# A change to a kernel

A Trainium2 kernel in raw Bass for eight cores. Each change is traced through the code before it is run; then its result is given, and at the end why.

## The inputs

From the reference program:

~~~python
D_MODEL = 1024
BATCH = 8
SEQ = 2048
DEPTH = 1
DEC_BATCH = 128
DEC_SEQ = 8
PAST_LEN = 16384
PAGE_SIZE = 128
D_CONV = D_MODEL
CONV_WIDTH = 3
POOL_WINDOWS = (2, 4, 8, 16)
N_POOL_GROUPS = len(POOL_WINDOWS)
D_POOL = D_MODEL
POOL_GROUP = D_POOL // N_POOL_GROUPS
POOL_BUF = max(POOL_WINDOWS) - 1
D_FF = 4 * D_MODEL
D_IN_ALL = 3 * D_CONV + D_POOL + 2 * D_MODEL
EPS = 1e-6
kernel_name = "gated_conv_pool_hybrid_step"
def setup_inputs(seed: int = 0) -> dict:
    key = jax.random.key(seed)
    ks = jax.random.split(key, 16)
    n = jax.random.normal
    f32 = jnp.float32
    return {
        "x_prompt": n(ks[0], (BATCH, SEQ, D_MODEL), f32),
        "x_sample": n(ks[1], (DEC_BATCH, DEC_SEQ, D_MODEL), f32),
        "state_conv": n(ks[2], (DEPTH, DEC_BATCH, CONV_WIDTH - 1, D_CONV), f32),
        "state_pool": n(ks[3], (DEPTH, DEC_BATCH, POOL_BUF, D_POOL), f32),
        "g_pre_mix": 1.0 + 0.05 * n(ks[4], (DEPTH, D_MODEL), f32),
        "w_in": n(ks[5], (DEPTH, D_MODEL, D_IN_ALL), f32) * D_MODEL ** -0.5,
        "b_gate": 0.1 * n(ks[6], (DEPTH, 2 * D_MODEL), f32),
        "w_conv": n(ks[7], (DEPTH, CONV_WIDTH, D_CONV), f32) * CONV_WIDTH ** -0.5,
        "w_out_conv": n(ks[8], (DEPTH, D_CONV, D_MODEL), f32) * D_CONV ** -0.5,
        "w_pool_group": n(ks[9], (DEPTH, N_POOL_GROUPS, POOL_GROUP, POOL_GROUP), f32) * POOL_GROUP ** -0.5,
        "pool_scale": 1.0 + 0.05 * n(ks[10], (DEPTH, D_POOL), f32),
        "w_o": n(ks[11], (DEPTH, D_MODEL, D_MODEL), f32) * D_MODEL ** -0.5,
        "g_post_mix": 1.0 + 0.05 * n(ks[12], (DEPTH, D_MODEL), f32),
        "g_pre_mlp": 1.0 + 0.05 * n(ks[13], (DEPTH, D_MODEL), f32),
        "w_up": n(ks[14], (DEPTH, D_MODEL, D_FF), f32) * D_MODEL ** -0.5,
        "w_down": n(ks[15], (DEPTH, D_FF, D_MODEL), f32) * D_FF ** -0.5,
        "g_post_mlp": 1.0 + 0.05 * n(jax.random.fold_in(key, 99), (DEPTH, D_MODEL), f32),
    }
~~~

## The kernel

This version passes the check below. Parts that the changes do not touch are left out, as marked.

~~~python
import numpy as np
from contextlib import ExitStack
import concourse.bass as bass
import concourse.mybir as mybir
from concourse.bass_utils import run_bass_kernel_spmd
F32 = mybir.dt.float32
BF16 = mybir.dt.bfloat16
ALU = mybir.AluOpType
AF = mybir.ActivationFunctionType
SZ = {F32: 4, BF16: 2}
D = 1024
KC = 8
DFF = 4096
EPS = 1e-6
NCORES = 8
POOL_W = (2, 4, 8, 16)
def _prod(xs):
    r = 1
    for x in xs:
        r *= int(x)
    return r
class _Op:
    __slots__ = ("eng", "fn", "deps", "signal", "pos", "dma", "name", "sig", "wait_val")
    def __init__(self, eng, fn, name):
        self.eng = eng
        self.fn = fn
        self.deps = set()
        self.signal = True
        self.pos = None
        self.dma = None
        self.name = name
        self.sig = None
        self.wait_val = None
class Prog:
    ENG = ("pe", "act", "dve", "pool", "sp")
    def __init__(self, nc):
        self.nc = nc
        self.engs = {"pe": nc.tensor, "act": nc.scalar, "dve": nc.vector,
                     "pool": nc.gpsimd, "sp": nc.sync}
        self.streams = {e: [] for e in self.ENG}
        self.recs = {}
        self.dma_cnt = {}
        self.out_dmas = []
# ... lines 44 to 56 left out
        def rec(base, ds):
            if not ds:
                return [(base, base + esz)]
            inner = esz + sum((c - 1) * s_ for s_, c in ds[1:])
            s0, c0 = ds[0]
            if s0 >= 2 * inner and c0 <= 32:
                out = []
                for i in range(c0):
                    out += rec(base + i * s0, ds[1:])
                return out
            return [(base, base + esz + sum((c - 1) * s_ for s_, c in ds))]
# ... lines 68 to 71 left out
    def _acc(self, op, ap, is_write):
        iv = self._iv(ap)
        if iv is None:
            return
        key, ivs, p0, p1 = iv
        if key == "PS":
            ivs = sorted({(b * 2048, b * 2048 + 2048) for lo, hi in ivs for b in range(lo // 2048, (hi - 1) // 2048 + 1)})
            p0, p1 = 0, 128
        for (lo, hi) in ivs:
            self._acc1(op, key, lo, hi, p0, p1, is_write)
    def _acc1(self, op, key, lo, hi, p0, p1, is_write):
# ... lines 83 to 99 left out
        self.recs[key] = new
    def add(self, eng, fn, reads=(), writes=(), signal=True, name="", dma=None):
        op = _Op(eng, fn, name)
        op.signal = signal
        op.dma = dma
        for ap in reads:
            if ap is not None and not isinstance(ap, (int, float)):
                self._acc(op, ap, False)
        for ap in writes:
            self._acc(op, ap, True)
        op.pos = len(self.streams[eng])
        self.streams[eng].append(op)
        return op
    def dma(self, q, out, in_, semkey, name="", is_output=False, deps=(), **kw):
        cnt = self.dma_cnt.get(semkey, 0) + 16
        self.dma_cnt[semkey] = cnt
        op = self.add(q, lambda e: e.dma_start(out=out, in_=in_, **kw), reads=[in_], writes=[out],
                      name=name, dma=(semkey, cnt))
        op.deps.update(deps)
        if is_output:
            self.out_dmas.append(op)
        return op
    def mm(self, out, lhsT, rhs, start, stop, signal=None, chain=False):
        sig = stop if signal is None else signal
        kw = dict(skip_group_check=True) if chain else {}
        return self.add("pe", lambda e: e.matmul(out, lhsT, rhs, start=start, stop=stop, **kw),
                        reads=[lhsT, rhs], writes=[out], signal=sig, name="mm")
    def tr(self, out, in_, ident, signal=True):
        return self.add("pe", lambda e: e.transpose(out, in_, ident), reads=[in_, ident], writes=[out],
                        signal=signal, name="tr")
    def act(self, out, in_, func, bias=None, scale=None, accum_out=None, name="act"):
        kw = {}
        if bias is not None:
            kw["bias"] = bias
        if scale is not None:
            kw["scale"] = scale
        if accum_out is not None:
            kw["accum_out"] = accum_out
        rd = [in_] + [x for x in (bias, scale) if x is not None and not isinstance(x, (int, float))]
        wr = [out] + ([accum_out] if accum_out is not None else [])
        return self.add("act", lambda e: e.activation(out, in_, func, **kw), reads=rd, writes=wr, name=name)
    def tt(self, eng, out, in0, in1, op, name="tt"):
        return self.add(eng, lambda e: e.tensor_tensor(out, in0, in1, op), reads=[in0, in1], writes=[out], name=name)
    def ts(self, eng, out, in0, s1, s2, op0, op1=None, name="ts"):
        rd = [in0] + [x for x in (s1, s2) if x is not None and not isinstance(x, (int, float))]
        if op1 is None:
            return self.add(eng, lambda e: e.tensor_scalar(out, in0, s1, s2, op0), reads=rd, writes=[out], name=name)
        return self.add(eng, lambda e: e.tensor_scalar(out, in0, s1, s2, op0, op1), reads=rd, writes=[out], name=name)
    def stt(self, eng, out, in0, scalar, in1, op0, op1, name="stt"):
        rd = [in0, in1] + ([scalar] if not isinstance(scalar, (int, float)) else [])
        return self.add(eng, lambda e: e.scalar_tensor_tensor(out, in0, scalar, in1, op0, op1),
                        reads=rd, writes=[out], name=name)
    def copy(self, eng, out, in_, name="copy"):
        if eng == "act":
            return self.act(out, in_, AF.Identity, name=name)
        return self.add(eng, lambda e: e.tensor_copy(out, in_), reads=[in_], writes=[out], name=name)
    def memset(self, eng, out, val, name="memset"):
        return self.add(eng, lambda e: e.memset(out, val), writes=[out], name=name)
    def emit(self, stack):
        nc = self.nc
        sems = {}
        for e in ("pe", "act", "dve", "pool"):
            sems[e] = stack.enter_context(nc.semaphore("s_" + e))
        for k in self.dma_cnt:
            sems[("dma", k)] = stack.enter_context(nc.semaphore("d_" + str(k)))
        fin = _Op("sp", None, "final")
        fin.deps = set(self.out_dmas)
# ... lines 167 to 180 left out
        for e in self.ENG:
            eng = self.engs[e]
            waited = {}
            for op in self.streams[e]:
                need = {}
                for d in op.deps:
# ... lines 187 to 189 left out
                    else:
# ... lines 191 to 194 left out
                        assert val is not None, (d.name, op.name)
                    if waited.get(key, 0) >= val:
                        continue
                    if need.get(key, 0) < val:
# ... lines 199 to 206 left out
                        ins.then_inc(sems[("dma", op.dma[0])], 16)
# ... lines 208 to 224 left out
T = 2176
NP = 2048
NT = 17
TGS = [(0, 512, "p"), (512, 512, "p"), (1024, 512, "p"), (1536, 512, "p"), (2048, 128, "s")]
HTG = [(0, 1), (2, 3, 4)]
HBASE = [0, 1024]
NSEQ = 16
O_H = 0
O_A = 34816
O_PL = O_A + 18432
O_T = O_PL + 9216
O_SPT = O_T + 24832
O_M = O_SPT + 7680
O_S = O_M + 18432
AR_BYTES = 210112
NCH = 33
O_W = 138432
LOW = 8
O_WPG = O_W + NCH * 2048
class Weights:
    def __init__(self, steps, loads):
        first, last = {}, {}
        for s, st in enumerate(steps):
            for key in st["w"]:
                first.setdefault(key, s)
                last[key] = s
        busy = [len(steps)] * LOW + [-1] * (NCH - LOW)
        self.window = {}
        self.at = {}
        for key in sorted(first, key=lambda k: first[k]):
            n, early = loads[key]["n"], loads[key].get("early", -1)
            best = None
            at = loads[key].get("at")
            for c in range(0, NCH - n + 1) if at is None else (at,):
                cand = (max(busy[c:c + n]), c)
# ... lines 260 to 263 left out
            self.window[key] = c
            self.at.setdefault(max(when + 1, early, 0), []).append((first[key], key))
            for i in range(c, c + n):
                busy[i] = last[key]
        for s in self.at:
            self.at[s].sort(key=lambda x: x[0])
def build_program():
    nc = bass.Bass("TRN2", target_bir_lowering=False)
    P = Prog(nc)
    def din(name, shape):
        return nc.dram_tensor(name, list(shape), F32, kind="ExternalInput").ap()
    def dout(name, shape):
        return nc.dram_tensor(name, list(shape), F32, kind="ExternalOutput").ap()
    x_p = din("x_p", [NP, D])
    x_s = din("x_s", [128, D])
    st_conv = din("st_conv", [128, KC, 32])
    st_pool = din("st_pool", [128, KC, 240])
    consts = din("consts", [128, 64])
    g_post_mix = din("g_post_mix", [D])
    g_pre_mlp = din("g_pre_mlp", [D])
    g_post_mlp = din("g_post_mlp", [D])
    w_a = din("w_a", [8, 128, 3, 1024])
    w_u = din("w_u", [4, 128, 2, 1024])
    w_m = din("w_m", [8, 128, 3, 1024])
    w_pg = din("w_pg", [128, 2048])
    w_o = din("w_o", [2, 128, 4096])
    w_up3 = din("w_up3", [8, 128, 3072])
    w_up1 = din("w_up1", [8, 128, 1024])
    w_dn = din("w_dn", [4, 4, 128, 2048])
    y_p = dout("y_p", [NP, D])
    y_s = dout("y_s", [128, D])
# ... lines 295 to 298 left out
    x1_d = nc.dram_tensor("x1_d", [NT, 128, D], F32, kind="Internal").ap()
    def xsrc(i):
        return x_p[i * 128:(i + 1) * 128, :] if i < 16 else x_s[:, :]
    def ydst(i):
        return y_p[i * 128:(i + 1) * 128, :] if i < 16 else y_s[:, :]
    stack = ExitStack()
    with stack:
        sb = lambda name, shape, dt: stack.enter_context(nc.sbuf_tensor(name, shape, dt))
        AR = sb("AR", [128, AR_BYTES // 2], BF16)
        IDB = sb("IDB", [128, 128], BF16)
        CS = sb("CS", [128, 72], F32)
        STT_ = sb("STAT", [128, 64], F32)
        ZO = sb("ZO", [128, KC, 2], F32)
        UO = sb("UO", [128, KC, 15], F32)
        SCT = sb("SCT", [128, KC, 32], F32)
        FAC = sb("FAC", [128, 5, 16], F32)
        PS = stack.enter_context(nc.psum_tensor("PS", [128, 8, 512], F32))
        def arv(off, dt, shape):
            return _view(AR, off, dt, shape)
        HH = [arv(O_H, BF16, [KC, 1024]), arv(O_H + 16384, BF16, [KC, 1152])]
        WPG = arv(O_WPG, BF16, [4, 2, 256])
        def hk(k, a, b):
            hf = 0 if a < 1024 else 1
            return HH[hf][:, k, a - HBASE[hf]:b - HBASE[hf]]
        def h_tile(i):
            hf = 0 if i < 8 else 1
            l = i * 128 - HBASE[hf]
            return HH[hf][:, :, l:l + 128]
# ... lines 327 to 330 left out
        def cs(col, n=1):
            return CS[:, col:col + n]
        stat_ctr = [0]
        def stat():
            i = stat_ctr[0] % 63
            stat_ctr[0] += 1
            return STT_[:, i:i + 1]
        clock = [0]
        bank_used = [0] * 8
        def touch(b):
            clock[0] += 1
            bank_used[b] = clock[0]
        def bank():
            b = min((i for i in range(8) if i not in held), key=lambda i: bank_used[i])
            touch(b)
            return b
        held = set()
        def grab():
            b = bank()
            held.add(b)
            return b
        def drop(b):
            held.discard(b)
            touch(b)
        def bank2():
            b = min(range(0, 8, 2), key=lambda i: max(bank_used[i], bank_used[i + 1]))
            touch(b)
            touch(b + 1)
            return b
        def pair(b):
            return bass.AP(PS, b * 512, [[4096, 128], [1, D]])
        ctr = {}
        def rot(key, n):
            i = ctr.get(key, 0) % n
            ctr[key] = ctr.get(key, 0) + 1
            return i
        def rstd_from(ss):
            P.act(ss, ss, AF.Sqrt, bias=cs(C_EPS), scale=1.0 / D, name="sqrt")
            P.add("dve", lambda e: e.reciprocal(ss, ss), reads=[ss], writes=[ss], name="rstd")
            return ss
        def bcast(v):
            return bass.AP(v.tensor, 0, [[0, 128], [1, D]])
        steps = []
        loads = {}
        def step(w, fn):
            steps.append({"w": w, "f": fn})
        XS = [arv(O_M + i * 4096, F32, [D]) for i in range(11)]
        Z = [arv(O_T + i * 4112, F32, [1028]) for i in range(2)]
        ZX = arv(O_SPT, F32, [1028])
        ZSX = [arv(O_T + 8224 + i * 640, F32, [16, 10]) for i in range(2)]
        XV = [arv(O_T + 9504 + i * 2048, F32, [512]) for i in range(2)]
        TCV = [arv(O_T + 13600 + i * 2048, F32, [512]) for i in range(2)]
        XN = [arv(O_T + 17696 + i * 2048, BF16, [D]) for i in range(3)]
        UC = [arv(O_T + i * 2112, F32, [527]) for i in range(3)]
        S1 = [arv(O_T + 6336 + i * 2048, F32, [512]) for i in range(2)]
        S2 = [arv(O_T + 10432 + i * 2048, F32, [512]) for i in range(2)]
        USX = [arv(O_T + 14528 + i * 1472, F32, [16, 23]) for i in range(2)]
        TMPC = arv(O_T + 17472, F32, [16])
        PB = arv(O_T + 17536, F32, [527])
        QB = arv(O_T + 19648, F32, [527])
        PSX = arv(O_T + 21760, F32, [16, 23])
        QSX = arv(O_T + 23232, F32, [16, 23])
        SPT = arv(O_SPT, F32, [KC, 240])
        o = O_S + 5376
        XR_, MT_, HN_ = [], [], []
        XR_.append([arv(o + i * 4096, F32, [D]) for i in range(3)])
        MT_.append([o + 12288, O_S])
        HN_.append([arv(o + 24576 + i * 2048, BF16, [D]) for i in range(5)])
        GPM = arv(o + 16384, F32, [D])
        GPL = arv(o + 20480, F32, [D])
        XR_.append([arv(b_, F32, [D]) for b_ in (143360, 147456, 76992, 81088, 85184, 55296)])
        MT_.append([68800, O_S])
        HN_.append([arv(b_, BF16, [D]) for b_ in (89280, 91328, 72896, 74944)])
        assert o + 24576 + 5 * 2048 <= O_W + LOW * 2048
        def chunk(key, c):
            base = O_W + (W.window[key] + c) * 2048
            return arv(base, BF16, [KC, 128])
        def block(key):
            return arv(O_W + W.window[key] * 2048, BF16, [KC, 512])
        P.dma("act", CS[:, 0:64], consts, "const")
        xload = {}
        def load_x(i, deps=()):
            xload[i] = P.dma("sp", XS[i % 11], xsrc(i), "x%d" % (i % 11), name="xload", deps=deps)
        IDF = arv(O_T + 9504, F32, [128])
        P.memset("pool", IDF, 0.0)
        P.add("pool", lambda e: e.affine_select(out=IDF, in_=IDF, compare_op=ALU.not_equal, fill=1.0, base=0,
                                                pattern=[[-1, 128]], channel_multiplier=1),
              reads=[IDF], writes=[IDF], name="ident")
        P.add("pool", lambda e: e.iota(FAC[:, 4, :], pattern=[[1, 16]], base=1, channel_multiplier=0,
                                       allow_small_or_imprecise_dtypes=True),
              writes=[FAC[:, 4, :]], name="iota")
        P.memset("dve", cs(C_EPS), EPS)
        P.act(STT_[:, 63:64], cs(C_EPS), AF.Sqrt, name="act_table_warm")
        P.copy("dve", IDB[:, :], IDF)
        def late_setup():
            for g, w in enumerate(POOL_W):
                P.ts("dve", FAC[:, g, :], FAC[:, 4, :], float(w), None, ALU.min)
                P.add("dve", lambda e, g=g: e.reciprocal(FAC[:, g, :], FAC[:, g, :]),
                      reads=[FAC[:, g, :]], writes=[FAC[:, g, :]], name="recip")
                P.ts("dve", FAC[:, g, :], FAC[:, g, :], float(w), None, ALU.mult)
                P.ts("dve", cs(C_PS + 2 * g, 2), cs(C_PS + 2 * g, 2), 1.0 / w, None, ALU.mult)
            P.dma("sp", SCT[:, :, :], st_conv, "stc", name="stload")
        def to_hT(src, i, gcol):
            b = bank()
            pb = PS[:, b, :].bitcast(BF16)
            for k in range(KC):
                P.tr(pb[:, k * 128:(k + 1) * 128], src[:, k * 128:(k + 1) * 128], IDB[:, :], signal=(k == KC - 1))
            gb = bass.AP(CS, gcol, [[72, 128], [1, KC], [0, 128]])
            P.tt("dve", h_tile(i), pb.rearrange("p (k t) -> p k t", t=128), gb, ALU.mult,
                 name="evacT")
            touch(b)
        def x_norm(i, eng="dve"):
            x = XS[i % 11]
            ss = stat()
            P.act(XN[i % 3], x, AF.Square, accum_out=ss, name="sq")
            rstd_from(ss)
            P.ts(eng, XN[i % 3], x, ss, None, ALU.mult, name="xn")
        def x_tr(i):
            to_hT(XN[i % 3], i, C_GM)
        for h in range(2):
            for j in range(8):
                if h == 0:
                    for c in range(3):
                        loads[("a", h, j, c)] = dict(n=1, early=max(0, min(j - 1, 3)) if j > 2 else 0)
                else:
                    loads[("a", h, j)] = dict(n=3)
        def a_keys(h, j):
            return [("a", h, j, c) for c in range(3)] if h == 0 else [("a", h, j)]
        def a_mm(j, tg, banks, cols=None, cset=(0, 1, 2)):
            h = 0 if tg < 2 else 1
            c0, n, kind = TGS[tg]
            lo, hi = cols or (0, n)
            for c in cset:
                wt = chunk(("a", 0, j, c), 0) if h == 0 else chunk(("a", h, j), c)
                for k in range(KC):
                    P.mm(PS[:, banks[c], lo:hi], wt[:, k, :], hk(k, c0 + lo, c0 + hi), start=(k == 0), stop=(k == KC - 1))
        def a_ew(j, tg, banks):
# ... lines 468 to 473 left out
            if kind == "p":
# ... lines 475 to 477 left out
                v = lambda ap: ap[:, 0:n]
                dst = ApT[:, j, l0:l0 + n]
                if tg == 2:
                    P.copy("act", zb[:, 0:2], ZO[:, j, :])
            else:
# ... lines 483 to 485 left out
                v = lambda ap: ap[:, 0:n].rearrange("p (s t) -> p s t", t=8)
                dst = ApT[:, j, l0:l0 + n].rearrange("p (s t) -> p s t", t=8)
                P.copy("act", zb[:, :, 0:2], SCT[:, j, :].rearrange("p (s t) -> p s t", t=2))
            P.copy("act", v(xv), v(PS[:, bxv, :]), name="xv")
            P.tt("dve", zsl(2, 2 + nn), v(PS[:, bcg, :]), v(xv), ALU.mult, name="z")
            P.act(v(tcv), zsl(0, nn), AF.Identity, scale=cs(C_WC + j), name="cv0")
            P.stt("dve", v(tcv), zsl(1, 1 + nn), cs(C_WC + 8 + j), v(tcv), ALU.mult, ALU.add, name="cv1")
# ... lines 493 to 498 left out
            elif tg in (1, 3):
                P.copy("act", ZO[:, j, :], zb[:, 1024:1026])
        def a_unit(j, tg, pre=(), post=()):
            def f():
                for fn in pre:
                    fn()
                banks = (bank(), bank(), bank())
                a_mm(j, tg, banks)
                a_ew(j, tg, banks)
                for fn in post:
                    fn()
            step(a_keys(0 if tg < 2 else 1, j), f)
        def warm(n):
            b = bank()
            wide = bass.AP(IDB, 0, [[128, 128], [0, 4], [1, 128]])
            for i in range(n):
                P.mm(PS[:, b, :].rearrange("p (a t) -> p a t", t=128), IDB[:, :], wide, start=True, stop=True,
                     signal=(i == n - 1))
        def head():
# ... lines 518 to 529 left out
            a_mm(0, 0, bk, (0, 128), (1,))
            x_tr(3)
            a_mm(0, 0, bk, (128, 256), (1,))
            a_mm(0, 0, bk, (256, 384), (1,))
# ... lines 534 to 537 left out
        def head2():
            bk = (bank(), bank(), bank())
            a_mm(1, 0, bk)
            x_norm(4, "pool")
            a_ew(1, 0, bk)
            x_norm(5, "pool")
        step(a_keys(0, 1), head2)
        def head3():
            bk = (bank(), bank(), bank())
            a_mm(2, 0, bk)
            x_tr(4)
            x_tr(5)
            x_norm(6, "pool")
            a_ew(2, 0, bk)
            x_norm(7, "pool")
        step(a_keys(0, 2), head3)
        def head4():
            bk = [(bank(), bank(), bank()) for _ in range(2)]
            for s in range(4):
                for j in range(2):
                    a_mm(j, 1, bk[j], (s * 128, s * 128 + 128))
                if s < 2:
                    x_tr(6 + s)
            for j in range(2):
                a_ew(j, 1, bk[j])
        step(a_keys(0, 0) + a_keys(0, 1), head4)
        a_unit(2, 1)
        order = [(j, tg) for j in range(3, 8) for tg in (0, 1)]
        x_at = {}
        for n_ in range(9):
            x_at[n_] = (8 + n_,)
        for n_, (j, tg) in enumerate(order):
            pre, post = [], []
            for i in x_at.get(n_, ()):
                pre.append(lambda i=i: x_norm(i))
                if i + 3 < NT:
                    pre.append(lambda i=i: load_x(i + 3))
            for i in x_at.get(n_ - 1, ()):
                post.append(lambda i=i: x_tr(i))
            if n_ == 1:
                post.append(late_setup)
            a_unit(j, tg, pre, post)
        for h in range(2):
            for g in range(4):
                loads[("u", h, g)] = dict(n=2, early=3)
            for m in range(8):
                loads[("m", h, m)] = dict(n=3, early=3)
        prev_uc = {}
        def u_unit(j, tg):
            h = 0 if tg < 2 else 1
            c0, n, kind = TGS[tg]
# ... lines 589 to 609 left out
            else:
# ... lines 611 to 614 left out
                outv = plT[:, pj, l0:l0 + n].rearrange("p (s t) -> p s t", t=8)
                P.copy("act", uc[:, :, 0:15], SPT[:, j, :].rearrange("p (s t) -> p s t", t=15))
            E = 15 + nn
            P.copy("act", sl(uc, 15, E), pu, name="u")
# ... lines 619 to 644 left out
        def m_unit(m, tg):
# ... lines 646 to 665 left out
            for b in (b1, b2, bA, bB):
                touch(b)
        def phase_b(h):
            tgs = HTG[h]
            for j in range(2):
                for tg in tgs:
                    step([("u", h, 0)], lambda j=j, tg=tg: u_unit(j, tg))
            for g in range(4):
                for mm_ in range(2):
                    m = 2 * g + mm_
                    for tg in tgs:
                        def f(m=m, tg=tg, g=g, mm_=mm_):
                            m_unit(m, tg)
                            if g < 3:
                                u_unit(2 * g + 2 + mm_, tg)
                        step([("m", h, m)] + ([("u", h, g + 1)] if g < 3 else []), f)
        for nh in range(2):
            loads[("o", nh)] = dict(n=4, at=LOW + 4 * nh)
        O_KEYS = [("o", 0), ("o", 1)]
        def s_buf(i):
            v = 0 if i < 8 else 1
            return (XR_[v][i % 3 if i < 8 else (i - 8) % 6], arv(MT_[v][i % 2], F32, [D]), arv(MT_[v][i % 2], BF16, [D]),
                    HN_[v][i % len(HN_[v])])
        def load_xr(i):
            P.dma("sp", s_buf(i)[0], xsrc(i), "xr%d" % (i % 6), name="xreload")
        s_bank = {}
        x1_store = {}
        def s_mm(i):
            l = i * 128 - HBASE[0 if i < 8 else 1]
            b2 = bank2()
            for nh in range(2):
                wo = block(("o", nh))
                for k in range(KC):
                    P.mm(PS[:, b2 + nh, :], mgT[:, k, l:l + 128], wo[:, k, :], start=(k == 0), stop=(k == KC - 1))
            s_bank[i] = b2
        def s_b1(i):
            b2 = s_bank.pop(i)
            pm = pair(b2)
            ss = stat()
            xr, mt, mtj, hn = s_buf(i)
            P.act(mtj, pm, AF.Square, accum_out=ss, name="sq_mix")
            rstd_from(ss)
            P.stt("dve", mt, pm, ss, GPM, ALU.mult, ALU.mult, name="mixn")
            touch(b2)
            touch(b2 + 1)
            P.tt("pool", xr, mt, xr, ALU.add, name="x1")
        def s_b2(i):
            x1, mt, mtj, hn = s_buf(i)
            x1_store[i] = P.dma("sp", x1_d[i, :, :], x1, "x1s%d" % (i % 6), name="x1store")
            ss = stat()
            P.act(hn, x1, AF.Square, accum_out=ss, name="sq_x1")
            rstd_from(ss)
            P.stt("dve", hn, x1, ss, GPL, ALU.mult, ALU.mult, name="hn")
            nx = i + 3 if i < 8 else i + 6
            if (i < 8 and nx < 8) or (i >= 8 and nx < NT):
                load_xr(nx)
            dst = h_tile(i)
            key = "ts%d" % (i % 6)
            cnt = P.dma_cnt[key] = P.dma_cnt.get(key, 0) + 16
            P.add("sp", lambda e: e.dma_start_transpose(out=dst, in_=hn), reads=[hn], writes=[dst], name="xpose",
                  dma=(key, cnt))
        def b0_first():
            P.dma("sp", SPT[:, :, :], st_pool, "stp", name="stload")
            P.dma("sp", GPM, bcast(g_post_mix), "gpm")
            P.dma("sp", GPL, bcast(g_pre_mlp), "gpl")
            for i in range(3):
                load_xr(i)
        n0 = len(steps)
        phase_b(0)
        f0 = steps[n0]["f"]
        steps[n0]["f"] = lambda: (b0_first(), f0())
        for j in range(8):
            for n_, tg in enumerate(HTG[1]):
                pre, post, w = [], [], a_keys(1, j)
                if n_ == 0:
                    post = [lambda j=j: s_mm(j)]
                    post += [lambda j=j: s_b1(j)]
                    w = w + O_KEYS
                elif n_ == 1:
                    post = [lambda j=j: s_b2(j)]
                a_unit(j, tg, pre, post)
                steps[-1]["w"] = w
        n1 = len(steps)
        phase_b(1)
        n_b = len(steps)
        def after(s, fn):
            f = steps[s]["f"]
            steps[s]["f"] = lambda: (f(), fn())
        def b_tail():
            b_last()
            for t in range(8, 13):
                load_xr(t)
        after(n_b - 7, b_tail)
        def b_last():
            P.dma("sp", ncp, ZO[:, :, :], "so0", is_output=True)
            P.dma("sp", npp, UO[:, :, :], "so1", is_output=True)
            P.dma("sp", ncs, SCT[:, :, :], "so2", is_output=True)
            P.dma("sp", nps, SPT[:, :, :], "so3", is_output=True)
        HT = [list(range(0, 8)), list(range(8, 16))]
        SMP = 16
        mlp_loads = {}
        def at_step(s, fn):
            mlp_loads.setdefault(s, []).append(fn)
        O_Y = 100352
        W0, W1, W2, W3 = (144576 + i * 16384 for i in range(4))
        LAY = [
            dict(ts=118784, u=[100352 + i * 2048 for i in range(9)],
                 raw=[171200 + i * 6144 for i in range(3)], a22=[189632 + i * 2048 for i in range(4)],
                 ws=[[197824 + e * 6144 + i * 2048 for i in range(3)] for e in range(2)], s1=None,
                 b=[W0, W2, W1, W3], t1=[116736 + i * 4096 for i in range(4)],
                 cr2=[133120 + i * 2048 for i in range(4)], cl2=[67584 + i * 2048 for i in range(4)]),
            dict(ts=O_Y, u=[W1 + i * 2048 for i in range(8)] + [189632],
                 raw=[W3, W3 + 6144, W0], a22=[W3 + 12288, W3 + 14336, W0 + 6144, W0 + 8192],
                 ws=[[W2 + e * 6144 + i * 2048 for i in range(3)] for e in range(2)], s1=[W0 + 10240, 191680],
# ... lines 780 to 782 left out
        GPO = arv(0, F32, [D])
        XLB = dict(enumerate((4096, 8192, 12288, 43008, 47104, 75776, 79872, 38912,
                              8192, 43008, 47104, 75776, 79872, 34816, 38912, 67584, 4096)))
        SMT = arv(12288, F32, [D])
        SA = arv(133120, BF16, [32, 128])
        JUNK = arv(141312, BF16, [D])
        hf2 = [slice(0, 512), slice(512, 1024)]
        def act_at(u, q, n=1):
            v = arv(O_A + (u // 8) * 32768 + q * 8192 + (u % 8) * 1024, BF16, [n * 512])
            return v
        def hq(half, q):
            return HH[half][:, 4 * (q // 2):4 * (q // 2) + 4, (q % 2) * 512:(q % 2) * 512 + 512]
        def ts_at(half, i):
            return arv(LAY[half]["ts"] + i * 4096, BF16, [4, 512])
        T_1, T_2, T_3, T_4 = range(4)
        def h_sums(half, which=range(4)):
            t1, t2, t3, t4 = (ts_at(half, i) for i in range(4))
            for o_, a_, b_ in [((t1, hq(half, 1), hq(half, 0)), (t2, hq(half, 3), t1),
                                (t3, hq(half, 3), hq(half, 1)), (t4, hq(half, 2), t2))[i] for i in which]:
                P.tt("dve", o_, a_, b_, ALU.subtract, name="hs")
        for n_, d_ in enumerate((6, 5, 3, 2)):
            after(n_b - d_, lambda n_=n_: h_sums(0, [n_]))
        def up_raw(half, b, i):
            L = LAY[half]
            off = L["raw"][b % 3] + i * 2048 if i < 3 else L["a22"][b % 4]
            return arv(off, BF16, [8, 128])
        def up_s(half, b, i):
            L = LAY[half]
            if i == 1:
                return up_raw(half, b, 2) if L["s1"] is None else arv(L["s1"][b % 2], BF16, [8, 128])
            return arv(L["ws"][b % 2][{2: 0, 3: 1, 4: 2}[i]], BF16, [8, 128])
        def load_up(half, b):
            L = LAY[half]
            P.dma("pool", arv(L["raw"][b % 3], BF16, [3072]), w_up3[b], "ur%d" % (b % 3), name="wload")
            P.dma("pool", arv(L["a22"][b % 4], BF16, [1024]), w_up1[b], "ua%d" % (b % 4), name="wload")
        def up_sums(half, b):
            a11, a12, a21, a22 = (up_raw(half, b, i) for i in range(4))
            s1, s2, s3, s4 = (up_s(half, b, i) for i in (1, 2, 3, 4))
            P.tt("dve", s3, a11, a21, ALU.subtract, name="ws")
            P.tt("dve", s1, a21, a22, ALU.add, name="ws")
            P.tt("dve", s2, s1, a11, ALU.subtract, name="ws")
            P.tt("dve", s4, a12, s2, ALU.subtract, name="ws")
        def up_mm(half, b, e, bk, wt, src, start):
            for k in range(4):
                P.mm(PS[:, bk, :], wt[:, 4 * e + k, :], src[:, k, :], start=(start and k == 0),
                     stop=(k == 3), chain=True)
        ub = {}
        def ubuf(half, kind, b, e):
            u = 2 * b + e
            base, n = {"p": (0, 2), "q": (2, 3), "c": (5, 2), "t": (7, 2)}[kind]
            return arv(LAY[half]["u"][base + u % n], F32, [512])
        def relu_sq(eng, dst, x):
            if eng == "act":
                P.act(x, x, AF.Relu, name="relu")
                P.act(dst, x, AF.Square, name="rsq")
            else:
                P.stt(eng, dst, x, 0.0, x, ALU.max, ALU.mult, name="rsq")
# ... lines 840 to 861 left out
        def up_fin(half, b, part):
            for e in range(2):
                u = 2 * b + e
                if part == 6:
                    relu_sq("act", act_at(u, 2), ubuf(half, "c", b, e))
                elif part == 7:
                    relu_sq("dve", act_at(u, 3), ubuf(half, "q", b, e))
                elif part == 4:
                    t = ubuf(half, "t", b, e)
                    P.tt("pool", act_at(u, 1), t, t, ALU.mult, name="sq21")
                else:
                    relu_sq("dve", act_at(u, 0), ubuf(half, "p", b, e))
# ... lines 874 to 951 left out
        def bq(half, q, u, n=1):
            return arv(LAY[half]["b"][q] + u * 1024, BF16, [n * 512])
        def y_at(u, n=1):
            return arv(O_Y + u * 1024, BF16, [n * 512])
        def load_dn(half, q, pieces=range(4)):
            for pc in pieces:
                P.dma("pool", bq(half, q, 4 * pc, 4), w_dn[q, pc], "dn%d_%d" % (q, pc), name="wload")
        def xl_at(i):
            return arv(XLB[i], F32, [D])
        def load_xl(*ts):
            for i in ts:
                P.dma("sp", xl_at(i), x1_d[i, :, :], "xl%d" % (i % 8 if i < 16 else 8), name="x1load", deps=[x1_store[i]])
        def d_mm(bk, lhs, i, rhs, us, start, stop, sig):
            for u in us:
                P.mm(PS[:, bk, :], lhs(u)[:, i * 128:(i + 1) * 128], rhs(u), start=(start and u == us[0]),
                     stop=(stop and u == us[-1]), signal=(sig and u == us[-1]), chain=True)
        A_ = [lambda u, q=q: act_at(u, q) for q in range(4)]
        def d_smp(half, bk, odd, q, pc, start, stop):
            us = range(4 * pc, 4 * pc + 4)
            for u in us:
                P.mm(PS[:, bk, :], SA[:, 2 * u + odd, :], bq(half, q, u), start=(start and u == us[0]),
                     stop=(stop and u == us[-1]), signal=(u == us[-1]))
# ... lines 974 to 986 left out
        def t1v(half, i, side=None):
            off = LAY[half]["t1"][i]
            return arv(off, F32, [D]) if side is None else arv(off + side * 2048, F32, [512])
        def a_sum(out_q, in0, in1, op):
            for g in range(2):
                P.tt("dve", out_q(8 * g, 8), in0(8 * g, 8), in1(8 * g, 8), op, name="as")
        def aq(q):
            return lambda u, n: act_at(u, q, n)
        def b_sum(half, out, in0, in1, op, pieces=range(4)):
            for pc in pieces:
                P.tt("dve", bq(half, out, 4 * pc, 4), bq(half, in0, 4 * pc, 4), bq(half, in1, 4 * pc, 4), op, name="bs")
        def out_tile(half, i, x, xl, ydst_):
            ss = stat()
            P.act(JUNK, x, AF.Square, accum_out=ss, name="sq_mlp")
            rstd_from(ss)
            P.stt("dve", x, x, ss, GPO, ALU.mult, ALU.mult, name="mlpn")
            P.tt("pool", x, x, xl, ALU.add, name="y")
            P.dma("sp", ydst_, x, "y%d" % (i % 4), name="ystore", is_output=True)
        def d0(half):
            a_sum(lambda u, n: y_at(u, n), aq(2), aq(3), ALU.add)
            a_sum(aq(2), aq(0), aq(2), ALU.subtract)
            if half == 0:
                P.dma("sp", GPO, bcast(g_post_mlp), "gpo")
            load_xl(*((0, 1, 2) if half == 0 else (SMP, 8)))
# ... lines 1011 to 1030 left out
        def cr2v(half, i):
            return arv(LAY[half]["cr2"][i], F32, [512])
        def cl2v(half, i):
            return arv(LAY[half]["cl2"][i], F32, [512])
# ... lines 1035 to 1079 left out
        def d4(half):
            load_xl(*((3, 4, 5, 6) if half == 0 else (9, 10, 11, 12)))
            for pc in range(4):
                us = range(4 * pc, 4 * pc + 4)
                for i in range(4):
                    d_mm(dn["b"][i], A_[0], i, lambda u: bq(half, 0, u), us, False, pc == 3, pc == 3)
            for i in range(4):
                x = t1v(half, i, 1)
                P.tt("dve", x, PS[:, dn["b"][i], :], x, ALU.add, name="C12")
            if half == 0:
                h_sums(1)
# ... lines 1091 to 1123 left out
        for n_, i in enumerate(tiles2):
            def fn(n_=n_, i=i):
                if n_ == 0:
                    load_xr(13)
                s_mm(i)
                s_b1(i)
                if n_ > 1:
                    s_b2(i - 2)
                if n_ == 6:
                    up_sums(0, 0)
# ... lines 1134 to 1136 left out
        for half in range(2):
            for p in range(9):
                def fn(half=half, p=p):
                    if p == 8:
                        up_step(half, p, [lambda pc=pc: d_p1(half, pc) for pc in range(4)],
                                [lambda: None, lambda: load_dn(1, 1, (0, 1, 2))] if half == 1 else ())
                    elif half == 0 and p == 0:
                        up_step(half, p, mid=[lambda: s_b2(NT - 2), lambda: s_b2(NT - 1)])
                    else:
                        up_step(half, p)
# ... lines 1147 to 1159 left out
                else:
                    if p == 4:
                        at_step(s_, lambda: load_dn(1, 0))
                    if p == 8:
                        at_step(s_, lambda: load_dn(1, 2))
            for n_, df in enumerate((d0, d1, d2, d3, d4, d5, d6)):
                def fn(df=df, half=half):
                    df(half)
                s_ = len(steps)
                step([], fn)
                if n_ == 0:
                    if half == 0:
                        at_step(s_, lambda: load_dn(0, 3))
                    else:
                        at_step(s_, lambda: (load_dn(1, 1, (3,)), load_dn(1, 3)))
                if n_ == 4 and half == 0:
                    at_step(s_, lambda: load_up(1, 0))
                    at_step(s_, lambda: load_up(1, 1))
        W = Weights(steps, loads)
        srcs = {}
# ... lines 1180 to 1190 left out
        wl = {}
        def issue(key, deps=()):
            n, c = loads[key]["n"], W.window[key]
            src = srcs[key]
            dst = arv(O_W + c * 2048, BF16, [n, 1024]) if len(src.shape) == 3 else arv(O_W + c * 2048, BF16, [n * 1024])
            wl[key] = P.dma("pool", dst, src, "w%d_%d" % (c, n), name="wload", deps=deps)
        for i in range(4):
            load_x(i)
        pending = []
        def flush(n):
            for key in pending[:n]:
                issue(key)
                if key == ("a", 0, 2, 2):
                    for i in range(4, 8):
                        load_x(i, [wl[("a", 0, 1, 1)]] if i == 4 else ())
            del pending[:n]
        for s, st in enumerate(steps):
            for _, key in W.at.get(s, ()):
                if key in [("a", 0, 1, 2), ("a", 0, 2, 0), ("a", 0, 2, 1), ("a", 0, 2, 2)]:
                    pending.append(key)
                    continue
                deps = ()
                if key == ("a", 0, 0, 0):
                    deps = [xload[0]]
                elif key == ("a", 0, 3, 0):
                    deps = [xload[5]]
                issue(key, deps)
                if key == ("a", 0, 3, 2):
                    for i in range(8, 11):
                        load_x(i, [wl[("a", 0, 3, 0)]] if i == 8 else ())
                if key == ("a", 0, 7, 2):
                    P.dma("pool", WPG[:, :, :, :], w_pg, "wpg")
            for fn in mlp_loads.get(s, ()):
                fn()
            st["f"]()
        nwait = P.emit(stack)
    return nc
_NC_CACHE = {}
def kernel(**inputs):
    f = lambda a: np.ascontiguousarray(np.asarray(a, dtype=np.float32))
    x_prompt = f(inputs["x_prompt"])
    x_sample = f(inputs["x_sample"])
    state_conv = f(inputs["state_conv"])[0]
    state_pool = f(inputs["state_pool"])[0]
    col = lambda v: f(v).reshape(-1, 128).T
    w_in = f(inputs["w_in"]).reshape(KC, 128, 6, 8, 128)
    cols = lambda s: w_in[:, :, s].transpose(2, 1, 0, 3)
    xv_, b_, c_, u_, gc_, gp_ = (cols(s) for s in range(6))
    oc_ = f(inputs["w_out_conv"]).reshape(KC, 128, 8, 128).transpose(2, 1, 0, 3)
    wide = lambda w, n: f(w).reshape(-1, KC, 128, n, 512)
    up_ = f(inputs["w_up"]).reshape(2, 4, 128, 8, 2, 2, 128).transpose(3, 2, 5, 0, 4, 1, 6).reshape(8, 128, 4, 1024)
    shared = {
        "consts": f(np.concatenate([col(inputs["b_gate"]), f(inputs["w_conv"]).reshape(3, 8, 128).transpose(2, 0, 1).reshape(128, 24),
                                    col(inputs["pool_scale"]), col(inputs["g_pre_mix"]), col(inputs["g_pre_mlp"])], axis=1)),
        "g_post_mix": f(inputs["g_post_mix"]).reshape(D),
        "g_pre_mlp": f(inputs["g_pre_mlp"]).reshape(D),
        "g_post_mlp": f(inputs["g_post_mlp"]).reshape(D),
        "w_a": f(np.stack([xv_, c_, b_], axis=2)).reshape(8, 128, 3, 1024),
        "w_u": f(u_.reshape(4, 2, 128, KC, 128).transpose(0, 2, 1, 3, 4)).reshape(4, 128, 2, 1024),
        "w_m": f(np.stack([oc_, gc_, gp_], axis=2)).reshape(8, 128, 3, 1024),
        "w_pg": f(f(inputs["w_pool_group"]).reshape(4, 2, 128, 256).transpose(2, 0, 1, 3)).reshape(128, 2048),
        "w_o": f(wide(inputs["w_o"], 2).transpose(0, 3, 2, 1, 4)).reshape(2, 128, 4096),
        "w_up3": f(up_[:, :, :3]).reshape(8, 128, 3072),
        "w_up1": f(up_[:, :, 3]).reshape(8, 128, 1024),
        "w_dn": f(f(inputs["w_down"]).reshape(4, 4, 2, 128, 2, 512).transpose(2, 4, 0, 3, 1, 5)).reshape(4, 4, 128, 2048),
    }
    in_maps = []
    for c in range(NCORES):
        m = dict(shared)
        m["x_p"] = x_prompt[c]
        m["x_s"] = x_sample[16 * c:16 * (c + 1)].reshape(128, D)
        m["st_conv"] = f(state_conv[16 * c:16 * (c + 1)].reshape(32, KC, 128).transpose(2, 1, 0))
        m["st_pool"] = f(state_pool[16 * c:16 * (c + 1)].reshape(240, KC, 128).transpose(2, 1, 0))
        in_maps.append(m)
    if "nc" not in _NC_CACHE:
        _NC_CACHE["nc"] = build_program()
    nc = _NC_CACHE["nc"]
    res = run_bass_kernel_spmd(nc, in_maps, core_ids=list(range(NCORES)))
    R = res.results
    back = lambda a, n: np.asarray(a).reshape(128, KC, n).transpose(2, 1, 0).reshape(n, D)
    y_prompt = np.stack([R[c]["y_p"] for c in range(NCORES)], axis=0)
    y_sample = np.concatenate([R[c]["y_s"].reshape(16, 8, D) for c in range(NCORES)], axis=0)
    ncp = np.stack([back(R[c]["ncp"], 2) for c in range(NCORES)], axis=0)[None]
    npp = np.stack([back(R[c]["npp"], 15) for c in range(NCORES)], axis=0)[None]
    ncs = np.concatenate([back(R[c]["ncs"], 32).reshape(16, 2, D) for c in range(NCORES)], axis=0)[None]
    nps = np.concatenate([back(R[c]["nps"], 240).reshape(16, 15, D) for c in range(NCORES)], axis=0)[None]
    return tuple(np.ascontiguousarray(a, dtype=np.float32) for a in (y_prompt, y_sample, ncp, npp, ncs, nps))
~~~

## The check

Each version is built for the chip and then run in the instruction-level simulator with its race detector on. The run must end, and the outputs must be finite and agree with the reference within bounds. A version can fail by a data race, a semaphore race, a deadlock, NaN or inf, wrong values, a read of memory that it has not written, or a refusal by the build. The simulator fills memory that was never written with NaN and refuses most reads of bytes that still belong to an earlier tile. The race detector takes semaphore waits and drains, with what follows from them, as order. Queue order serves between TensorE's matmuls and transposes, except in the row-tile case below; on another engine it does not order a compute instruction's write after an earlier compute instruction's read, whatever the distance. It also counts as data races, when nothing orders them, two engines on one PSUM bank and 32-partition quadrant, reads included; two matmuls from different row tiles of one tiling mode into one bank and quadrant; and two Pool instructions in which different Q7 cores both read or both write the same 16 partitions, the cores being counted from each operand's start partition. A wait on an engine's compute instruction covers its earlier compute instructions. Most reads of SBUF or PSUM bytes last written under another tensor's name are refused, padding included.

## Change 1, to the kernel above

~~~diff
--- before.py
+++ after.py
@@ -279,6 +279,7 @@
     st_conv = din("st_conv", [128, KC, 32])
     st_pool = din("st_pool", [128, KC, 240])
     consts = din("consts", [128, 64])
+    g_pre_mix = din("g_pre_mix", [D])
     g_post_mix = din("g_post_mix", [D])
     g_pre_mlp = din("g_pre_mlp", [D])
     g_post_mlp = din("g_post_mlp", [D])
@@ -374,7 +375,11 @@
         loads = {}
         def step(w, fn):
             steps.append({"w": w, "f": fn})
-        XS = [arv(O_M + i * 4096, F32, [D]) for i in range(11)]
+        XSB = [O_M + i * 4096 for i in range(11)] + [O_M + i * 4096 for i in (5, 6, 7)] + \
+              [O_M + i * 4096 for i in (11, 12, 13)]
+        XS = [arv(b_, F32, [D]) for b_ in XSB]
+        XSN = [arv(b_, BF16, [D]) for b_ in XSB]
+        GM = arv(O_PL, F32, [D])
         Z = [arv(O_T + i * 4112, F32, [1028]) for i in range(2)]
         ZX = arv(O_SPT, F32, [1028])
         ZSX = [arv(O_T + 8224 + i * 640, F32, [16, 10]) for i in range(2)]
@@ -410,7 +415,7 @@
         P.dma("act", CS[:, 0:64], consts, "const")
         xload = {}
         def load_x(i, deps=()):
-            xload[i] = P.dma("sp", XS[i % 11], xsrc(i), "x%d" % (i % 11), name="xload", deps=deps)
+            xload[i] = P.dma("sp", XS[i], xsrc(i), "x%d" % (i % 11), name="xload", deps=deps)
         IDF = arv(O_T + 9504, F32, [128])
         P.memset("pool", IDF, 0.0)
         P.add("pool", lambda e: e.affine_select(out=IDF, in_=IDF, compare_op=ALU.not_equal, fill=1.0, base=0,
@@ -440,11 +445,19 @@
                  name="evacT")
             touch(b)
         def x_norm(i, eng="dve"):
-            x = XS[i % 11]
+            x = XS[i]
             ss = stat()
             P.act(XN[i % 3], x, AF.Square, accum_out=ss, name="sq")
             rstd_from(ss)
-            P.ts(eng, XN[i % 3], x, ss, None, ALU.mult, name="xn")
+            if i < 8:
+                P.ts(eng, XN[i % 3], x, ss, None, ALU.mult, name="xn")
+            else:
+                P.stt("dve", XSN[i], x, ss, GM, ALU.mult, ALU.mult, name="xn")
+        def xpose(src, i, key):
+            cnt = P.dma_cnt[key] = P.dma_cnt.get(key, 0) + 16
+            dst = h_tile(i)
+            P.add("sp", lambda e: e.dma_start_transpose(out=dst, in_=src), reads=[src], writes=[dst], name="xpose",
+                  dma=(key, cnt))
         def x_tr(i):
             to_hT(XN[i % 3], i, C_GM)
         for h in range(2):
@@ -572,8 +585,6 @@
                 pre.append(lambda i=i: x_norm(i))
                 if i + 3 < NT:
                     pre.append(lambda i=i: load_x(i + 3))
-            for i in x_at.get(n_ - 1, ()):
-                post.append(lambda i=i: x_tr(i))
             if n_ == 1:
                 post.append(late_setup)
             a_unit(j, tg, pre, post)
@@ -719,21 +730,22 @@
             nx = i + 3 if i < 8 else i + 6
             if (i < 8 and nx < 8) or (i >= 8 and nx < NT):
                 load_xr(nx)
-            dst = h_tile(i)
-            key = "ts%d" % (i % 6)
-            cnt = P.dma_cnt[key] = P.dma_cnt.get(key, 0) + 16
-            P.add("sp", lambda e: e.dma_start_transpose(out=dst, in_=hn), reads=[hn], writes=[dst], name="xpose",
-                  dma=(key, cnt))
-        def b0_first():
-            P.dma("sp", SPT[:, :, :], st_pool, "stp", name="stload")
+            xpose(hn, i, "ts%d" % (i % 6))
+        def after(s_, fn):
+            f = steps[s_]["f"]
+            steps[s_]["f"] = lambda: (f(), fn())
+        n0 = len(steps)
+        phase_b(0)
+        def b0_vectors():
             P.dma("sp", GPM, bcast(g_post_mix), "gpm")
             P.dma("sp", GPL, bcast(g_pre_mlp), "gpl")
             for i in range(3):
                 load_xr(i)
-        n0 = len(steps)
-        phase_b(0)
         f0 = steps[n0]["f"]
-        steps[n0]["f"] = lambda: (b0_first(), f0())
+        steps[n0]["f"] = lambda: (P.dma("sp", SPT[:, :, :], st_pool, "stp", name="stload"), f0())
+        for i in range(8, NT):
+            after(n0 + i - 7, lambda i=i: xpose(XSN[i], i, "tx%d" % (i % 9)))
+        after(n0 + 12, b0_vectors)
         for j in range(8):
             for n_, tg in enumerate(HTG[1]):
                 pre, post, w = [], [], a_keys(1, j)
@@ -748,9 +760,6 @@
         n1 = len(steps)
         phase_b(1)
         n_b = len(steps)
-        def after(s, fn):
-            f = steps[s]["f"]
-            steps[s]["f"] = lambda: (f(), fn())
         def b_tail():
             b_last()
             for t in range(8, 13):
@@ -1203,6 +1212,7 @@
                 if key == ("a", 0, 2, 2):
                     for i in range(4, 8):
                         load_x(i, [wl[("a", 0, 1, 1)]] if i == 4 else ())
+                    P.dma("sp", GM, bcast(g_pre_mix), "gm")
             del pending[:n]
         for s, st in enumerate(steps):
             for _, key in W.at.get(s, ()):
@@ -1242,6 +1252,7 @@
     shared = {
         "consts": f(np.concatenate([col(inputs["b_gate"]), f(inputs["w_conv"]).reshape(3, 8, 128).transpose(2, 0, 1).reshape(128, 24),
                                     col(inputs["pool_scale"]), col(inputs["g_pre_mix"]), col(inputs["g_pre_mlp"])], axis=1)),
+        "g_pre_mix": f(inputs["g_pre_mix"]).reshape(D),
         "g_post_mix": f(inputs["g_post_mix"]).reshape(D),
         "g_pre_mlp": f(inputs["g_pre_mlp"]).reshape(D),
         "g_post_mlp": f(inputs["g_post_mlp"]).reshape(D),
~~~

### Trace

1. The hunks, in order.
   - A DRAM input `g_pre_mix` [1024] is added.
   - `XS` becomes 17 entries from `XSB`. `XSN` are bf16 views on the same bases, and `GM` is fp32 [D] at `O_PL`.
   - `load_x` and `x_norm` index `XS[i]`, while the semaphore key stays `i % 11`.
   - For i ≥ 8, `x_norm` writes `XSN[i]` through `stt` with `GM`. A helper `xpose` is added.
   - The phase-A `x_tr(i)` for tiles 8 to 16 is removed.
   - `s_b2` calls `xpose`, and `after` moves up.
   - `b0_first` is split: the SPT load stays at n0, nine transposes go after n0+1 to n0+9, and GPM, GPL and three `load_xr` go after n0+12.
   - The `GM` load is placed in `flush`, and the host passes `g_pre_mix`.

2. Addresses.
   - `O_PL` = 53248, `O_T` = 62464, `O_SPT` = 87296, `O_M` = 94976, `O_S` = 113408.
   - `XSB` has 11+3+3 = 17 entries, so index 16 exists.
   - Tiles 8, 9, 10 lie at 127744, 131840, 135936. Tiles 11, 12, 13 lie at 115456, 119552, 123648. Tiles 14, 15, 16 lie at 140032, 144128, 148224, ending at 152320.
   - All of these fit in AR.

3. Do tiles 14 to 16 land on live weights? Chunks 0 to 7 span 138432 to 154816. `busy = [len(steps)] * LOW + [-1] * ...` makes them the costliest candidates, and `("o", nh)` is pinned at LOW or above. The choice lines 260 to 263 are left out. The assertion that HN ends at or below `O_W + LOW * 2048` shows that this area is reserved for other tiles.

4. Slot reuse. `load_x(11)` follows `x_norm(8)` and overwrites slot 5, which held x5. Its readers are sq(5) on ACT and xn(5) on Pool in `head2`, both earlier in program order, and `add` with `reads=[in_]`, `writes=[out]` records the conflict. Tiles 12 and 13 do the same with the readers in `head3`. Slots 8 to 10 are loaded once, so nothing overwrites `XSN[8..10]` in phase A.

5. Semaphore reuse: load 11 increments `x0` from 16 to 32, but now writes slot 5. Can its increments meet the old wait for 16?
   - Load 11 waits for xn(5) on Pool. That follows the DVE reciprocal of tile 5, which follows ACT's sq(5), behind sq(0).
   - The earlier `x0` waits on these engines are thus past. The Pool wait for weight ("a",0,0,0) precedes xn(5) on the Pool stream.
   - Loads 14, 15, 16 (`x3`, `x4`, `x5`) have fresh bytes and no reader to wait for. SP issues them after load 13, which waits for xn(7) on Pool and so follows xn(3) to xn(5).
   - The extra `x5` dependency of weight ("a",0,3,0) stands on Pool at step 2, after the wait that xn(5) already makes and before the xn(6) that `head3` adds. Those increments come later too.

6. Is the in-place `stt` legal? Output element j occupies bytes 2j, and input element j bytes 4j, so an ascending stream writes only over elements already read. The Trainium skill's VectorE page warns of overlapping operands where a 2-port mode can engage. That mode needs a single source; this instruction has two SBUF tensors, `x` and `GM`, so both ports are not spent on one tensor. All operands start at partition 0. ACT's sq(i) reads x first, and `stt` needs its `ss`, so the write is ordered after that read.

7. Who writes `GM`, and when? `flush` issues the broadcast with ("a",0,2,2), beside `load_x(4..7)`, which `head2` needs. `head` is partly left out, but x_norm(4) requires that call to have come already. x_norm(8) runs several steps later and takes the DMA as its dependency. `O_PL` to `O_PL`+4096 is pooled output in phase B; the printed phase-A buffers are HH below O_A, O_A itself (ending at 53248), O_T and above. The first `plT` write is at n0, after x_norm(16), and is ordered by the recorded read.

8. The value. Before, bf16(x·rstd) was transposed and multiplied by C_GM per feature. Now x·rstd·g with g along the free dimension is transposed unscaled. That is the same product with one rounding fewer. Tiles 0 to 7 still go through `to_hT` with C_GM, so no tile is scaled twice or left unscaled.

9. Do the bf16 tiles survive to their transposes?
   - In phase B, mgT covers 94976 to 113408, below the lowest tile at 115456. SPT is below 94976.
   - XR (118784 up), GPM (135168) and GPL (139264) would overwrite tiles, but their loads are now after n0+12 and the last transpose is after n0+9. The old place at n0 would have destroyed them.
   - HN (143360 up) and MT are first written in the half-1 A units.
   - At n0+4 the order is m_unit(0), u_unit, then xpose(11). Does m_unit write at 115456? Its body is partly left out. The gate-sized temporaries S1 and S2 are declared in O_T, and no phase-B temporary is printed in O_S. The printed lines show no clobber; this stays the weakest point.

10. The transposes themselves.
    - Sources are [128, 1024] bf16 at 32-byte multiples, and destinations are `h_tile(i)`, the form `s_b2` uses for 16 tiles.
    - All are issued from SP. The Trainium skill's DMA page warns of corruption between two transposing streams; here there is one.
    - Keys `tx8, tx0..tx7` are nine distinct semaphores, each used once. With `gm` that adds ten. Roughly 80 other keys and at most 58 weight keys stay below the 256 on the core, of which some are reserved.
    - HH[1] is read first by half-1 `a_mm`, after phase_b(0); phase_b(0) reads HH[0]. PE therefore takes a dependency on each transpose.

11. Later overwrites. GPM at n0+12 covers part of tile 10, and XR covers tiles 12, 13 and 8. Queue order does not finish the earlier DMA, but `reads=[src]` in `xpose` records the read and the new DMA's `writes=[out]` meets it. `_acc1` and `emit` are partly left out; `load_xr(nx)` after `x1store` is the same DMA-after-DMA pattern.

12. Deadlock and closures. Every SP wait points to an operation earlier in program order, so no cycle forms. phase_b(0) has 4+16 = 20 steps, so n0+12 exists and precedes the first s_b1. `i=i` binds each tile, `src` and `dst` are locals of each call, and `after` is now defined before its first use. Removing `x_tr` changes only the bank rotation; accesses remain recorded per bank.

13. Weighing. No fault was followed to a failure. The riskiest new access is `xpose(XSN[i], i, ...)`, reading tiles during phase B. It is closed by `after(n0 + 12, b0_vectors)`, with the mgT end at 113408. The remaining doubt is an unseen m_unit scratch in O_S. The forecast is a pass.

Verdict before the run: it passes the check (chance of passing: 85 in 100).

### Result

The version passed the check. It also gave the right result on a Trainium2 chip.

## Why change 1 passed

A near version failed with a semaphore race:

~~~text
SemaphoreRace: SP (I-10196) waits for semaphore $155 d_tx4 >= 16, which can be met by SP (I-10176) (incremented it to 16) and also by SP (I-10194) (incremented it to 32): on hardware the wait may pass after either.
~~~

From that version to this one:

~~~diff
--- before.py
+++ after.py
@@ -745,5 +745,5 @@
         steps[n0]["f"] = lambda: (P.dma("sp", SPT[:, :, :], st_pool, "stp", name="stload"), f0())
         for i in range(8, NT):
-            after(n0 + i - 7, lambda i=i: xpose(XSN[i], i, "tx%d" % (i % 6)))
+            after(n0 + i - 7, lambda i=i: xpose(XSN[i], i, "tx%d" % (i % 9)))
         after(n0 + 12, b0_vectors)
         for j in range(8):
~~~

The easiest place to break was the completion counting of the nine new transposes. Between them and `after(n0 + 12, b0_vectors)` nothing printed on SP waits for each in turn, so several can be outstanding on one queue.

With `i % 6`, tiles 8 to 16 take keys 2, 3, 4, 5, 0, 1, 2, 3, 4, so tiles 10 and 16 share `tx4`. The GPM load writes 135168 to 139264, over the bf16 tile 10 at 135936 to 137984, and must wait for that tile's transpose at `d_tx4 >= 16`. By then the tile 16 transpose has been issued too.

The message shows this: SP I-10196 can be met by I-10176 (16) or I-10194 (32). Only tiles 10 and 16 use `tx4`, so the two increments are their transposes. The message gives only ids for the instructions, but the first later SP operation over tile 10's bytes is the GPM load, which makes it the waiter.

`"tx%d" % (i % 9)` gives each of the nine tiles its own semaphore, so 16 has one meaning. The deciding rule is in the message: a wait for an earlier DMA's count must not be one that a later DMA in flight on the same semaphore can also meet; the Trainium skill's DMA page advises one semaphore per in-flight slot, because a later DMA's early engine completions can fill an earlier DMA's count. The reads recorded by `xpose` then order GPM, GPL and the `load_xr` writes after the transposes of the tiles they overwrite.

The trace in hindsight. The forecast was right, and step 10 decided it: "nine distinct semaphores, each used once" closes the very risk of the near version, though it did not say what sharing would break.

Step 10 is false in "the form `s_b2` uses for 16 tiles": `s_b2` runs for tiles 0 to 16, 17 tiles. Step 12 is false in "changes only the bank rotation": removing `x_tr` also removes the PE transposes and the DVE `evacT` writes of `h_tile` for tiles 8 to 16, replaced by `xpose`.

Steps 3, 9 and 11 rested on left-out lines (window choice, `m_unit`, `_acc1` and `emit`). The "Roughly 80 other keys" of step 10 holds: beside the weights, `gm` and the new transposes, the printed code names 76 DMA keys, and four engine semaphores make 80. Step 11 leaves out that GPL covers tile 14, and its "part of tile 10" is true only of the fp32 slot: GPM covers the whole bf16 tile. The pass settles the doubt about `m_unit` scratch over the tiles in this run.

To carry over. When DMAs that used to be spaced out are issued in a run on one queue, list the semaphore key of each and check that each repeat of a key is ordered after its earlier increments or after every wait for its earlier count, above all where a later overwrite waits for that earlier count.
